# A change to a kernel

A Trainium2 kernel in raw Bass. Each change is traced through the code before it is run; then its result is given, and at the end why.

## The inputs

From the reference program:

~~~python
D_MODEL = 1024
BATCH = 1
SEQ = 1024
DEPTH = 1
DEC_BATCH = 8
DEC_SEQ = 4
PAST_LEN = 1024
PAGE_SIZE = 128
HEAD_DIM = 64
NSA_HEADS = 8
NSA_GROUPS = 2
NSA_HPG = NSA_HEADS // NSA_GROUPS
RET_HEADS = 4
RET_DK = 64
RET_DV = 64
MEM_HEADS = 4
N_MEM = 256
CMP_BLK = 32
CMP_STRIDE = 16
CMP_HID = 256
SLC_BLK = 64
N_SEL = 16
WINDOW = 512
Q_BLK = 128
RET_CHUNK = 128
N_EXPERTS = 32
TOP_K = 4
D_FF = 1024
SWIGLU_LIMIT = 7.0
SWIGLU_ALPHA = 1.702
MOE_BLK = 128
EPS = 1e-6
NEG = -1e30
BIG = 1e9
ROPE_BASE = 10000.0
SLC_RATIO = SLC_BLK // CMP_STRIDE
CMP_OVL = CMP_BLK // CMP_STRIDE - 1
NSA_Q_COLS = NSA_HEADS * HEAD_DIM
NSA_KV_COLS = 2 * NSA_GROUPS * HEAD_DIM
NSA_GATE_COLS = 3 * NSA_HEADS
RET_QK_COLS = RET_HEADS * RET_DK
RET_V_COLS = RET_HEADS * RET_DV
MEM_Q_COLS = MEM_HEADS * HEAD_DIM
SPLIT_SIZES = (NSA_Q_COLS, NSA_KV_COLS, NSA_KV_COLS, NSA_KV_COLS, NSA_GATE_COLS,
               RET_QK_COLS, RET_QK_COLS, RET_V_COLS, RET_V_COLS, MEM_Q_COLS)
~~~

The reference program's inputs, by name, type and shape:

~~~text
x_prompt: float32 [1, 1024, 1024]
x_sample: float32 [8, 4, 1024]
mem_prompt: float32 [1, 256, 1024]
cache_cmp_kv: float32 [1, 80, 128, 2, 2, 64]
cache_slc_kv: float32 [1, 80, 128, 2, 2, 64]
cache_win_kv: float32 [1, 8, 512, 2, 2, 64]
state_ret: float32 [1, 8, 4, 64, 64]
cache_mem_kv: float32 [1, 8, 256, 2, 4, 64]
page_table: int32 [8, 8]
norm1_g: float32 [1, 1024]
w_in: float32 [1, 1024, 2584]
q_norm_g: float32 [1, 64]
k_norm_cmp_g: float32 [1, 64]
k_norm_slc_g: float32 [1, 64]
k_norm_win_g: float32 [1, 64]
cmp_pe_k: float32 [1, 32, 64]
cmp_w1_k: float32 [1, 2048, 256]
cmp_w2_k: float32 [1, 256, 64]
cmp_pe_v: float32 [1, 32, 64]
cmp_w1_v: float32 [1, 2048, 256]
cmp_w2_v: float32 [1, 256, 64]
ret_norm_g: float32 [1, 64]
mem_norm_g: float32 [1, 1024]
w_mem_kv: float32 [1, 1024, 512]
mem_q_norm_g: float32 [1, 64]
mem_k_norm_g: float32 [1, 64]
w_out: float32 [1, 1024, 1024]
norm2_g: float32 [1, 1024]
w_router: float32 [1, 1024, 32]
b_router: float32 [1, 32]
w_up: float32 [1, 32, 1024, 2048]
b_up: float32 [1, 32, 2048]
w_down: float32 [1, 32, 1024, 1024]
b_down: float32 [1, 32, 1024]
~~~

## The kernel

This version passes the check below. Parts that the changes do not touch are left out, as marked.

~~~python
import concourse.bass as bass
from concourse import mybir
from contextlib import ExitStack
ALU = mybir.AluOpType
ACT = mybir.ActivationFunctionType
AX = mybir.AxisListType
F32 = mybir.dt.float32
BF16 = mybir.dt.bfloat16
I32 = mybir.dt.int32
P = 128
D = 1024
KC = D // P
S = 1024
PT = S // P
DB, QS = 8, 4
SR = DB * QS
T = S + SR
NT = PT + 1
HD = 64
G, HPG = 2, 4
# ... lines 21 to 26 left out
NCMP = 63
# ... lines 28 to 32 left out
NE, TOPK, FF = 32, 4, 1024
# ... lines 34 to 40 left out
NG = -(-CAP // 32)
# ... lines 42 to 44 left out
PAD = 32 * NG
TROWS = -(-(T + PAD) // 256) * 256
def shape_tables():
# ... lines 48 to 87 left out
    ds = np.zeros((P, 4, SR))
# ... lines 89 to 112 left out
    at, packed = {}, []
# ... lines 114 to 153 left out
def phase_project(nc, k):
    i, o, at, C = k.i, k.o, k.at, k.C
    NA = NT + MT
    REST = (IN - 2048) // 4
# ... lines 158 to 161 left out
    with ExitStack() as ctx:
# ... lines 163 to 285 left out
        def _(pool):
            for t in range(NA):
                R, zz = rows(t), z[t % 2]
                pool.wait_ge(s_zev, zs(t + 1))
                if t < NT:
# ... lines 291 to 295 left out
                    nc.gpsimd.tensor_copy(k.gate[:R, t, :], zz[:R, CGT:CGT + 24]).then_inc(s_pool, 1)
# ... lines 297 to 306 left out
        def _(pe):
# ... lines 308 to 418 left out
            def keep_clock(n, out=None):
                for _ in range(n):
                    nc.tensor.matmul(sTp[:, 0, :] if out is None else out, ident, ident, start=True, stop=True)
# ... lines 422 to 435 left out
        def _(act):
# ... lines 437 to 444 left out
            def evict_z(t):
# ... lines 446 to 450 left out
                for n, (c0, cn) in enumerate(slices(t)):
# ... lines 452 to 461 left out
                    nc.scalar.copy(zz[:R, c0:c0 + cn], zp[s % 2][:R, :cn]).then_inc(s_zev, 1)
# ... lines 463 to 469 left out
            def evict_sample():
# ... lines 471 to 477 left out
                for n in range(4):
                    nc.scalar.copy(zz[:SR, 512 * n:512 * n + 512], zp[0][32 * n:32 * n + 32, :]).then_inc(s_zev, 1)
                evict_post(t - 1, 2)
                act.wait_ge(s_zmm, zs(t) + 6)
                for n in range(4):
                    c0 = 2048 + REST * n
                    ins = nc.scalar.copy(zz[:SR, c0:c0 + REST], zp[1][32 * n:32 * n + 32, :REST])
                ins.then_inc(s_zev, 2)
# ... lines 486 to 502 left out
            def evict_post(t, step):
# ... lines 504 to 506 left out
                if step == 2:
                    act.wait_ge(s_pt, g + 1)
                    if t >= NT:
                        nc.scalar.copy(k.mkT[:, :, (t - NT) * P:(t - NT + 1) * P], pt[g % 2][:, 0:2, :]).then_inc(s_ptev, 1)
# ... lines 511 to 514 left out
                    nc.scalar.copy(k.ksT[:, tk], q[:, 0, :R])
                    nc.scalar.copy(k.kwT[:, tk], q[:, 1, :R])
                    nc.scalar.activation(k.mqT[:, :, tk], q[:, 2:4, :R], ACT.Copy, scale=gq[:, 1:2]).then_inc(s_ptev, 1)
                if step == 3 and t < NT:
                    act.wait_ge(s_pt, g + 3)
                    nc.scalar.copy(k.rT[:, 0:4, :R], pt[g % 2][:, :, :R]).then_inc(s_ptev, 1)
                    act.wait_ge(s_pt, g + 4)
                    nc.scalar.copy(k.rT[:, 4:6, :R], pt[(g + 1) % 2][:, 0:2, :R]).then_inc(s_ptev, 1)
# ... lines 523 to 536 left out
        def _(dve):
            n_dc = [0]
            def link(ins):
                n_dc[0] += 1
                ins.then_inc(s_dc, 1)
                dve.wait_ge(s_dc, n_dc[0])
# ... lines 543 to 603 left out
            def retention_mask(t):
                dve.wait_ge(s_sT, t + 1)
                own = lambda ap, a: ap.rearrange("p (i a) n -> p a i n", a=2)[:, a]
                for a in range(2):
                    ins = nc.vector.tensor_tensor(own(sTm, a), (sTp, xT[1])[a][:, 0:2, :],
                                                  own(C[:, at["dmaskT"]].rearrange("p (h n) -> p h n", h=4), a), ALU.mult)
                ins.then_inc(s_sTm, 1)
            def retention_out(t):
                dve.wait_ge(s_o, t + 1)
                nc.vector.tensor_copy(k.oret[:, t, :], oR[:, 0:256])
                for pair in range(2):
                    for a in range(2):
                        own = slice(64 * a, 64 * a + 64)
                        state = Rbd[pair][own, own]
                        ins = nc.vector.scalar_tensor_tensor(out=state, in0=state, scalar=C[own, at["decay"]][:, pair:pair + 1],
                                                             in1=oR[own, 256 + 64 * pair:320 + 64 * pair], op0=ALU.mult, op1=ALU.add)
                ins.then_inc(s_R, 1)
# ... lines 621 to 648 left out
def phase_compress(nc, k):
    i, o, at, C, B = k.i, k.o, k.at, k.C, k.B
# ... lines 651 to 654 left out
    with ExitStack() as ctx:
# ... lines 656 to 662 left out
        after = [at_free(2048 * kv, 2048).rearrange("p (s q r x) -> p s q r x", s=2, q=16, r=8) for kv in range(2)]
# ... lines 664 to 702 left out
        s_bp, s_rc, s_tb, s_gn = sem("pe_bias_parts_copied"), sem("s_ret_out_copied"), sem("sample_tables_loaded"), sem("ret_gain_loaded")
# ... lines 704 to 719 left out
        def _(sp):
# ... lines 721 to 725 left out
            sp.dma_start(gain[:], i["ret_norm_g"].broadcast_to([P, HD])).then_inc(s_gn, 16)
# ... lines 727 to 745 left out
        def _(act):
            act.dma_start(k.value_w[0], wv[:, 0:12:2]).then_inc(s_w[1], 16)
            for op, gi, kv, *half in SEQ:
                nb = SRC[gi][1]
                if op == "T":
                    act.wait_ge(s_t, 2 * kv + 2)
                    nc.scalar.copy(by_phase(xT[kv][:, 1, :]), in_order(tp[(2 * kv + 1) % 3])).then_inc(s_te[1], 1)
                if (op, gi, kv) == ("T", 0, 1):
                    for done, value in k.z_stored:
                        act.wait_ge(done, value)
                    for R, ts in ((P, slice(0, PT)), (SR, slice(PT, NT))):
                        nc.scalar.activation(silu[:R, ts], k.rg[:R, ts], ACT.Sigmoid).then_inc(s_sg, 1)
                    load_pages(k, act, 1, BOTH, range(4), ACT_PAGES, s_xa[1])
                if op == "M":
# ... lines 760 to 766 left out
                    else:
# ... lines 768 to 770 left out
                        nc.scalar.copy(middle[n % 2][:], mid[n % 2]).then_inc(s_mc, 1)
# ... lines 772 to 924 left out
        def _(dve):
            n_dc = [0]
            def link(ins):
                n_dc[0] += 1
                ins.then_inc(s_dc, 1)
                dve.wait_ge(s_dc, n_dc[0])
            parts = ((P, slice(0, PT), 0, 4 * PT), (SR, slice(PT, NT), 4 * PT, 4 * NT))
# ... lines 932 to 947 left out
            def turned(kv):
# ... lines 949 to 1005 left out
            def gates():
                dve.wait_ge(s_sg, 2)
                dve.wait_ge(s_gn, 16)
# ... lines 1009 to 1021 left out
            for op, gi, kv, *half in SEQ:
# ... lines 1023 to 1028 left out
                if op == "T":
                    turned(kv)
# ... lines 1031 to 1066 left out
def phase_prompt(nc, k):
    i, o, at, C, B = k.i, k.o, k.at, k.C, k.B
# ... lines 1069 to 1103 left out
    with ExitStack() as ctx:
# ... lines 1105 to 1121 left out
        s_sc, s_nm, s_ex, s_p = sem("scores_done"), sem("neg_max_ready"), sem("exp_done"), sem("p_scaled")
# ... lines 1123 to 1132 left out
        def _(sp):
            for h in range(4):
                own = slice(64 * (h % 2), 64 * (h % 2) + 64)
# ... lines 1136 to 1147 left out
            sp.wait_ge(s_sc, ex_by[-1])
# ... lines 1149 to 1156 left out
        def _(pe):
            ident = C[:, at["ident"]]
            def scores(x):
                kind, qt, c = UNITS[x]
                q = slice(qt * P, qt * P + P)
# ... lines 1162 to 1176 left out
                else:
# ... lines 1178 to 1189 left out
                    else:
# ... lines 1191 to 1195 left out
                        for gg in range(G):
# ... lines 1197 to 1199 left out
                            if gg == 0:
                                mm.then_inc(s_sc, 1)
                mm.then_inc(s_sc, 1)
# ... lines 1203 to 1276 left out
        def _(act):
            def exponentials(x):
# ... lines 1279 to 1286 left out
                if kind == "M":
                    if qt:
                        act.wait_ge(s_t, last_step[("M", qt - 1, 0)] + 1)
                    for h in range(4):
                        c0 = 512 * (h % 2) + 256 * (h // 2)
                        ins = nc.scalar.activation(Pm[:, h, :], t[:, c0:c0 + 256], ACT.Exp, bias=nm[:, r, h:h + 1],
                                                   accum_out=den[:, r, h:h + 1])
                    ins.then_inc(s_ex, 1)
# ... lines 1295 to 1299 left out
                for g in range(G):
# ... lines 1301 to 1303 left out
                    ins = nc.scalar.activation(pbuf(qt, c)[:, g, b:b + w], src, ACT.Exp, bias=nm[:, r, g:g + 1],
                                               accum_out=den[:, r, g:g + 1])
                    if wide(x) or g:
                        ins.then_inc(s_ex, 1)
            def evict(y):
# ... lines 1309 to 1315 left out
                nc.scalar.copy(PTs[y % NPT][:w, 0:n], ptp[y % 2][:w, 0:n]).then_inc(s_te, 1)
            for t in range(NT):
                act.wait_ge(s_rt, t + 1)
                src = op[t % 2][:, 0:2 * P].rearrange("p (m x) -> p m x", m=2)[:, :, :rows(t)]
                nc.scalar.copy(k.mixT[:, 4:6, t * P:t * P + rows(t)], src).then_inc(s_re, 1)
            nc.scalar.activation(k.gate[:, 0:PT, :], k.gate[:, 0:PT, :], ACT.Sigmoid).then_inc(s_sg, 1)
            nc.scalar.activation(k.gate[:SR, PT, :], k.gate[:SR, PT, :], ACT.Sigmoid).then_inc(s_sg, 1)
# ... lines 1323 to 1330 left out
        def _(dve):
            n_dc = [0]
            def link(ins):
                n_dc[0] += 1
                ins.then_inc(s_dc, 1)
                dve.wait_ge(s_dc, n_dc[0])
            def maxima(x):
                kind, qt, c = UNITS[x]
                t, r = sc[x % 2], x % 4
                dve.wait_ge(s_sc, ex_by[x] - wide(x))
# ... lines 1341 to 1343 left out
                if kind == "C":
# ... lines 1345 to 1348 left out
                    ins = nc.vector.tensor_tensor(Pc[:], s3, bc(cst[:, 0, :], NCMP), ALU.add)
                elif kind == "M":
                    ins = red(nm[:, r, :].rearrange("p (i a) -> p a i", a=2), t[:].rearrange("p (a i n) -> p a i n", a=2, i=2))
                elif not wide(x):
                    ins = red(nm[:, r, 0:2], t[:].rearrange("p (g n) -> p g n", g=G)[:, :, 0:width(kind, qt)])
                else:
                    red(nm[:, r, 0:1], sc[0][:, 0:width(kind, qt)]).then_inc(s_nm, 1)
                    dve.wait_ge(s_sc, ex_by[x])
                    ins = red(nm[:, r, 1:2], sc[1][:, 0:width(kind, qt)])
                ins.then_inc(s_nm, 1)
            def scale(x):
# ... lines 1360 to 1362 left out
                if kind == "C":
                    link(nc.vector.tensor_reduce(cst[:, 1, :], Pc[:], AX.X, ALU.add))
                    link(nc.vector.reciprocal(cst[:, 1, :], cst[:, 1, :]))
                    branch = k.gate[:, qt, :].rearrange("p (g c x) -> p c g x", g=G, x=3)[:, :, :, 0]
# ... lines 1367 to 1370 left out
                    ins = nc.vector.tensor_tensor(Pc[:], Pc[:], bc(cst[:, 2, :], NCMP), ALU.mult)
                elif kind == "M":
                    link(nc.vector.reciprocal(rs[:, r, :], den[:, r, :]))
                    ins = nc.vector.tensor_tensor(Pm[:], Pm[:], bc(rs[:, r, :], 256), ALU.mult)
                else:
                    link(nc.vector.reciprocal(rs[:, r, 0:G], den[:, r, 0:G]))
                    w, b = width(kind, qt), base(kind)
                    for g in range(G):
                        p = pbuf(qt, c)[:, g, b:b + w]
                        gt = (g * HPG + c) * 3 + (1 if kind == "L" else 2)
                        ins = nc.vector.tensor_scalar(p, p, rs[:, r, g:g + 1], k.gate[:, qt, gt:gt + 1], ALU.mult, ALU.mult)
                ins.then_inc(s_p, 1)
            def output(n):
                qt = n // 2
                q = slice(qt * P, qt * P + P)
# ... lines 1386 to 1391 left out
            def spread_queries():
                dve.wait_ge(s_qz, 1)
                for st in range(2):
                    for g in range(G):
                        h = slice(64 * g, 64 * g + 64)
# ... lines 1397 to 1399 left out
                for a in range(2):
                    h = slice(64 * a, 64 * a + 64)
# ... lines 1402 to 1432 left out
def load_caches(eng, k, pool):
    for b in range(DB // 2):
        for pg in range(PAGES):
# ... lines 1436 to 1439 left out
            src = k.i["cache_slc_kv"][0, bass.ds(page, 1)].rearrange("o t k g d -> (o t) (k g d)")
# ... lines 1441 to 1448 left out
def load_w_out(eng, k, half, mix_loaded):
    wv = k.i["w_out"][0]
    c0 = slice(half * 512, half * 512 + 512)
# ... lines 1452 to 1455 left out
def phase_sample(nc, k):
    i, o, at, C, B = k.i, k.o, k.at, k.C, k.B
# ... lines 1458 to 1462 left out
    with ExitStack() as ctx:
# ... lines 1464 to 1491 left out
        def load_half(eng, c0, pages, loaded):
            for b in range(NB):
                for pg in pages:
                    n = (NB + b) * PAGES + pg
                    page = eng.value_load(k.pages[0:1, n:n + 1], min_val=0, max_val=i["cache_slc_kv"].shape[1] - 1)
                    src = i["cache_slc_kv"][0, bass.ds(page, 1)].rearrange("o t k g d -> (o t) (k g d)")
# ... lines 1498 to 1527 left out
        def _(pe):
# ... lines 1529 to 1569 left out
            def new_rows(st):
# ... lines 1571 to 1575 left out
                nc.tensor.matmul(sN[:, 128:152], B[:SR, at["rowsel"]][:, st * P:st * P + P], k.gate[:SR, PT, :],
# ... lines 1577 to 1687 left out
        def evict_keys(eng, copy, ch, e):
            for u in range(4):
# ... lines 1690 to 1695 left out
                copy(kT[:, ch % 2, u, :], tp[n % 3][:].rearrange("p a b -> p (a b)")).then_inc(s_te[e], 1)
        @block.scalar
        def _(act):
# ... lines 1699 to 1705 left out
            def turned_p(st):
                act.wait_ge(s_pt, 6 * st + 3)
                nc.scalar.copy(PTs[:, 0, :], tp[1][:].rearrange("p a b -> p (a b)")).then_inc(s_pe[1], 1)
            load_memory(act, k, (6, 7))
            exponential(Pr[:, CM:], sN[:, 64:64 + NCMP], nm[:, 0, 0:1], den[:, 0, 0:1], 1)
            for ch in range(5):
                evict_keys(act, nc.scalar.copy, ch, 1)
# ... lines 1713 to 1722 left out
            for ch in range(5, 8):
                evict_keys(act, nc.scalar.copy, ch, 1)
# ... lines 1725 to 1728 left out
        def _(dve):
            n_dc = [0]
            def link(ins):
                n_dc[0] += 1
                ins.then_inc(s_dc, 1)
                dve.wait_ge(s_dc, n_dc[0])
# ... lines 1735 to 1799 left out
            def mix(st):
                dve.wait_ge(s_ot, 1 if st == 0 else 3)
                for g in range(G):
                    h = slice(64 * g, 64 * g + 64)
# ... lines 1804 to 1835 left out
            for a in range(2):
                h = slice(64 * a, 64 * a + 64)
# ... lines 1838 to 1853 left out
def phase_moe(nc, k):
    i, at, C, B = k.i, k.at, k.C, k.B
    with ExitStack() as ctx:
# ... lines 1857 to 1876 left out
        hot, M = sb("onehot", [P, 2, TOPK, NE]), sb("chosen", [P, NT, NE])
        v8, i8, f8 = sb("top8", [P, 8]), sb("top8_at", [P, 8], mybir.dt.uint32), sb("top4_at", [P, TOPK])
        gd, gs = sb("gate_exp", [P, 2, TOPK]), sb("gate_sum", [P, 2])
        pair = sb("token_gate", [P, PT, TOPK, 2])
        slot, hd = sb("slot", [P, NE]), sb("slot_hot", [P, TOPK, NE])
        dest, pair_s, dest_s = sb("dest", [P, PT, TOPK], I32), sb("token_gate_s", [P, 2]), sb("dest_s", [P, 1], I32)
# ... lines 1883 to 1885 left out
        slots0 = sb("first_slots", [P, 4])
        U = [nat.rearrange("p (h c n) -> p h c n", h=2, c=KC), k.early[:]]
        Dn = mix[:, 0:8 * D].rearrange("p (q c n) -> p q c n", q=2, c=4)
        got, turned = sb("slot_rows", [P, 2, 32, 2]), sb("slot_columns", [P, 2, 2, 32])
        idx, gate = sb("row_index", [P, 8 * NE], I32), k.rT[:].rearrange("p a b -> p (a b)")[:, 0:8 * NE]
        idx_n, gate_n, bu_n = sb("row_index_cur", [P, 4, 8], I32), sb("gates_cur", [P, 2, 8]), sb("b_up_cur", [P, 4, 16])
# ... lines 1892 to 1896 left out
        hT, yT = (old[:, n * KC * PAD:(n + 1) * KC * PAD].rearrange("p (c n) -> p c n", c=KC) for n in range(2))
# ... lines 1898 to 1902 left out
        ones_e, nb, inc, st, over, cap = (row(n) for n in range(6))
# ... lines 1904 to 1909 left out
        up = [op[0][j].rearrange("p (h n) -> p h n", h=2) for j in range(2)]
        dn = [op[1][j] for j in range(2)]
        spread = tp[0][:].rearrange("p a b -> p (a b)")
# ... lines 1913 to 1919 left out
        s_m, s_rk, s_e, s_ge, s_d, s_sc = (sem("chosen_ready"), sem("ranks_done"), sem("gate_diff"), sem("gate_exp_done"),
# ... lines 1921 to 1923 left out
        s_pc, s_fi, s_ri, s_pd = sem("partial_counts"), sem("first_expert_ready"), sem("gate_sum_inverted"), sem("sample_gates_ready")
        s_ct, s_pl, s_or = sem("rows_counted"), sem("places_ready"), sem("order_spread")
        s_b, s_bt, s_bc, s_n = sem("bias_loaded"), sem("bias_transposed"), sem("bias_ready"), sem("order_ready")
        s_u = [sem(f"up_piece_loaded{q}") for q in range(2)]
        s_wd = [sem(f"down_piece_loaded{q}") for q in range(2)]
        s_i0, s_hs = sem("first_slots_loaded"), sem("sample_h_stored")
        s_il, s_io, s_is, s_ix = sem("slots_loaded"), sem("block_slots_loaded"), sem("slots_spread"), sem("row_index_ready")
        s_tu, s_rp, s_gc, s_gn = sem("slots_turned"), sem("slots_replicated"), sem("gate_columns_ready"), sem("gates_cur_ready")
        s_z, s_ov = sem("buffers_zeroed"), sem("overflow_listed")
        s_xg, s_hT = [sem(f"rows_gathered{a}") for a in range(NG)], sem("rowsT_ready")
        s_bu, s_up, s_gl, s_ln, s_sg, s_gm, s_a = (sem("b_up_ready"), sem("up_done"), sem("glu_ready"), sem("lin_ready"),
# ... lines 1935 to 1947 left out
        s_ls, s_li, s_lg, s_le = sem("last_slots_loaded"), sem("last_rows_listed"), sem("last_rows_summed_loaded"), sem("last_rows_stored")
# ... lines 1949 to 1957 left out
        slots = k.slot_dram.rearrange("e r w -> (e r) w")
# ... lines 1959 to 1974 left out
        groups = lambda n: sum(groups_of[:n]) if isinstance(n, int) else 4 * n + (sum(groups_of) - 4 * NE)
        added = lambda n: sum(groups_of[:min(n, LAST)]) if isinstance(n, int) else 4 * n + (sum(groups_of[:LAST]) - 4 * NE)
        gathers = lambda a, n: sum(g > a for g in groups_of[:n]) if isinstance(n, int) else n + (sum(g > a for g in groups_of) - NE)
        block = ctx.enter_context(nc.Block())
        def need(eng, semaphore, value, absorb=False):
            if isinstance(value, int) and value <= 0:
                return
            eng.wait_ge(semaphore, value)
            if absorb and not isinstance(value, int):
# ... lines 1984 to 1995 left out
        def ordered_expert(eng, n):
            at_place = first[0:1, 0:1] if n == 0 else k.order[0:1, PLACES[n]:PLACES[n] + 1]
            return eng.value_load(at_place, min_val=0, max_val=NE - 1)
        def overflow_expert(eng, b):
            return eng.value_load(obe[0:1, bass.ds(b, 1)], min_val=0, max_val=NE - 1)
        def load_first_slots(eng, e, quads):
            src = k.slot_dram[bass.ds(e, 1), 0:P, 0:1].rearrange("o (a j) w -> (o j) a w", j=32)
            with nc.allow_non_contiguous_dma(reason="one list, small"):
                for q in quads:
                    eng.dma_start(slots0[32 * q:32 * q + 32, :].unsqueeze(2), src).then_inc(s_i0, 16)
        def load_slots(eng, h):
            eng.dma_start(got[:, h], k.slot_dram[16 * h:16 * h + 16, 0:256, :].rearrange("e (a i) w -> e a (i w)", i=32)).then_inc(s_il, 16)
        @block.sync
        def _(sp):
            wu = i["w_up"][0].rearrange("e (k p) (h q n) -> e p k h q n", p=P, h=2, q=2)
            wd = i["w_down"][0].rearrange("e (q k p) n -> e p q k n", p=P, q=2)
            pick = lambda ap, e: ap[bass.ds(e, 1)].rearrange("o p k n -> (o p) k n")
# ... lines 2013 to 2021 left out
            def load_up(e, q):
                for h in range(2):
                    sp.dma_start(U[q][:, h], pick(wu[:, :, :, h, q, :], e)).then_inc(s_u[q], 16)
# ... lines 2025 to 2036 left out
            for t in range(PT):
                if t + 2 < NT:
                    load_x(t + 2)
                if t == PT - 1:
                    sp.wait_ge(s_fi, 1)
                    e0 = ordered_expert(sp, 0)
                    load_up(e0, 0)
                sp.wait_ge(s_h, t + 1)
                sp.dma_start(k.acc_dram[t * P:t * P + P, :], x2[t % 2]).then_inc(s_st[t % 2], 16)
                sp.dma_start(k.h_dram[t * P:t * P + P, :], h[t % 2][:]).then_inc(s_st[t % 2], 16)
# ... lines 2047 to 2055 stand in the diff
                sp.wait_ge(s_xg[a], 16)
            load_up(e0, 1)
            for a in range(2, groups_of[0]):
                sp.wait_ge(s_xg[a], 16)
            load_down(e0)
            sp.wait_ge(s_n, 1)
            last = ordered_expert(sp, LAST)
            sp.dma_start(last_slots, k.slot_dram[bass.ds(last, 1), 0:P, :].rearrange("o p w -> (o p) w")).then_inc(s_ls, 16)
            sp.dma_start(last_bias, i["b_down"][0][bass.ds(last, 1), :]).then_inc(s_ls, 16)
            for n in range(1, NE):
                e = ordered_expert(sp, n)
                for q in range(2):
                    sp.wait_ge(s_up, 8 * n + 4 * q - 4)
                    load_up(e, q)
                sp.wait_ge(s_dn, 8 * n)
                load_down(e)
            def body(b):
                start = sp.value_load(obs[0:1, bass.ds(b, 1)], min_val=0, max_val=NE * TROWS - OB)
                need(sp, s_ix, b + NE, absorb=True)
                sp.dma_start(got_o[0:4], slots[bass.ds(start, OB), :].rearrange("(a i) w -> a i w", i=32)).then_inc(s_io, 16)
                e = overflow_expert(sp, b)
                for q in range(2):
                    need(sp, s_up, 8 * (b + NE) + 4 * q - 4)
# ... lines 2079 to 2088 left out
            sp.wait_ge(s_up, 8 * LAST + 4)
# ... lines 2090 to 2099 left out
        def _(pool):
            at_rows = lambda ap: bass.IndirectOffsetOnAxis(ap=ap, axis=0)
            def gather(n, index, ng):
                need(pool, s_hT, groups(n), absorb=True)
                for a in range(ng):
                    nc.gpsimd.indirect_dma_start(out=xg[:, a, :], out_offset=None, in_=h_quarters, in_offset=at_rows(index(a))).then_inc(s_xg[a], 16)
            def add_rows(n, index, ng):
                need(pool, s_acc, added(n) * 16, absorb=True)
                for a in range(ng):
                    need(pool, s_ys, added(n) + a + 1, absorb=True)
                    nc.gpsimd.indirect_dma_start(out=acc_quarters, out_offset=at_rows(index(a)), in_=ysb[:, a, :], in_offset=None,
                                                 compute_op=ALU.add).then_inc(s_acc, 16)
            for t in range(PT):
                pool.wait_ge(s_d, t + 1)
# ... lines 2114 to 2128 stand in the diff
            gather(1, placed(1), groups_of[1])
            pool.wait_ge(s_st[0], 32 * 4 + 64)
            for n in range(LAST):
                add_rows(n, placed(n), groups_of[n])
                if n + 2 < NE:
                    pool.wait_ge(s_ix, n + 3)
# ... lines 2135 to 2137 left out
            nc.gpsimd.indirect_dma_start(out=last_sum, out_offset=None, in_=k.acc_dram, in_offset=at_rows(last_idx[:, 0:1])).then_inc(s_lg, 16)
            pool.wait_ge(s_fin, 16 * NT)
            for h in range(2):
                pool.wait_ge(s_yT, 8 * LAST + 4 * (h + 1))
                half_row = last_sum[:, 512 * h:512 * h + 512]
                nc.gpsimd.indirect_dma_start(out=xp_halves, out_offset=at_rows(last_idx[:, 1 + h:2 + h]), in_=half_row, in_offset=None,
                                             bounds_check=2 * S - 1, oob_is_err=False).then_inc(s_le, 16)
                nc.gpsimd.indirect_dma_start(out=xs_halves, out_offset=at_rows(last_idx[:, 3 + h:4 + h]), in_=half_row, in_offset=None,
                                             bounds_check=2 * SR - 1, oob_is_err=False).then_inc(s_le, 16)
            def body(b):
                index = lambda a: idx_o[:, a:a + 1]
                need(pool, s_ix, b + NE + 1, absorb=True)
                gather(b + NE, index, 4)
                add_rows(b + NE, index, 4)
            def put_back():
                pool.wait_ge(s_pre, 1)
                nc.gpsimd.indirect_dma_start(out=k.acc_dram, out_offset=at_rows(last_idx[:, 0:1]), in_=last_base, in_offset=None).then_inc(s_prd, 16)
# ... lines 2155 to 2157 left out
        def _(pe):
# ... lines 2159 to 2225 left out
            def ranks(t):
                R = rows(t)
                pe.wait_ge(s_m, t + 1)
                if t >= 1:
                    pe.wait_ge(s_d, t)
                nc.tensor.matmul(rk[:R, 0:NE], ones[:, :R], before_me[:, t, :], start=True, stop=False)
                nc.tensor.matmul(rk[:R, 0:NE], B[:, at["before"]][:, :R], M[:, t, :], start=False, stop=True).then_inc(s_rk, 1)
            def keep_clock(n):
                for _ in range(n):
                    nc.tensor.matmul(op[0][0], ident, C[:, 0:512], start=True, stop=True)
# ... lines 2236 to 2246 left out
            for t in range(1, PT):
# ... lines 2248 to 2253 left out
                if t == PT - 1:
                    pe.wait_ge(s_d, t - 2)
# ... lines 2256 to 2276 left out
            pe.wait_ge(s_ss, 2 * PT + 1)
            nc.tensor.matmul(op[1][1][:, 64:65], quarters[:].rearrange("p q j -> p (q j)"), ss[:, PT:PT + 1], start=True, stop=True).then_inc(s_sq, 1)
            router_sample(1)
            keep_clock(2)
# ... lines 2281 to 2287 stand in the diff
                    mm = nc.tensor.matmul(first_list[32 * q:32 * q + 32], column_of[:, t, :], group_of[:, t, :], start=t == 0, stop=t == PT)
            mm.then_inc(s_fl, 1)
            ranks(PT)
            nc.tensor.matmul(op[1][0][:, 0:NE], ones[:], before_me[:, NT, :], start=True, stop=False)
# ... lines 2292 to 2294 left out
            keep_clock(1)
            pe.wait_ge(s_pl, 1)
            nc.tensor.matmul(op[1][1][:, 0:NE], number[:], hot32[:], start=True, stop=True).then_inc(s_or, 1)
            def spread_slots():
                pe.wait_ge(s_tu, 1)
                for q in range(4):
                    mm = nc.tensor.matmul(spread.rearrange("p (w h q j) -> p q h w j", w=2, h=2, q=4)[:, q], rep[:, q, :], turned[:],
                                          start=(q == 0), stop=(q == 3))
                mm.then_inc(s_rp, 1)
            def product(out, weights, rows_in, start, stop):
                if rows_in.shape[1] > PAIRED:
                    return nc.tensor.matmul(out, weights, rows_in, start=start, stop=stop)
                for y in range(2):
# ... lines 2308 to 2316 stand in the diff
                    for h in range(2):
                        w0 = (c % 4) * P
# ... lines 2319 to 2325 stand in the diff
                    pe.wait_ge(s_wd[1], n * 16 + 16)
                    pe.wait_ge(s_yT, n * 8)
                    pe.wait_ge(s_ls, 32)
                    for half_of in range(2):
                        c0 = slice(512 * half_of, 512 * half_of + 512)
                        nc.tensor.matmul(dn[half_of][:], ones[0:1, :], last_bias[:, c0], start=True, stop=False)
                        for kk in range(KC):
                            if half_of == 0:
                                pe.wait_ge(s_a, n * 8 + kk + 1)
                            mm = nc.tensor.matmul(dn[half_of][:], aT[:, kk, :P], Dn[:, kk // 4, kk % 4, c0],
                                                  start=False, stop=(kk == KC - 1))
                        mm.then_inc(s_dn, 4)
                    return
                for d in range(8):
                    if d == 0:
                        need(pe, s_wd[0], n * 16 + 16)
                        need(pe, s_wd[1], n * 16 + 16)
                    need(pe, s_yT, n * 8 + max(d - 1, 0))
                    for kk in range(KC):
                        if d == 0:
# ... lines 2346 to 2352 stand in the diff
        @block.scalar
        def _(act):
            def square(t, n):
                act.wait_ge(s_x2, 2 * t + 1 + n)
# ... lines 2357 to 2364 left out
            def evict(t):
                for y in range(2):
# ... lines 2367 to 2369 left out
                    nc.scalar.copy(hT_e[:, 4 * y:4 * y + 4, :], tp[y][:]).then_inc(s_te, 1)
                if t < PT - 1:
                    act.wait_ge(s_ra, t + 1)
                    nc.scalar.copy(partial, rp[:, P:2 * P]).then_inc(s_rb, 1)
# ... lines 2374 to 2397 left out
            nc.scalar.copy(hT_e[:, 0, :], tp[0][:, 0, :]).then_inc(s_te, 1)
# ... lines 2399 to 2405 left out
            act.wait_ge(s_ri, 1)
            for j in range(TOPK):
                last = nc.scalar.activation(pair_s[SR * j:SR * j + SR, 1:2], gd[:SR, PT % 2, j:j + 1], ACT.Copy,
                                            scale=gs[:SR, PT % 2:PT % 2 + 1])
# ... lines 2410 to 2419 stand in the diff
                    nc.scalar.activation(ysb[:, a, :], ysb[:, a, :], ACT.Copy, scale=gate(a)).then_inc(s_ys, 1)
# ... lines 2421 to 2428 stand in the diff
                nc.scalar.copy(bd[:], k.bdT[:, bass.ds(e * 8, 8)]).then_inc(s_bd, 1)
# ... lines 2430 to 2435 stand in the diff
                if isinstance(n, int) and n == LAST:
                    return
                need(act, s_bd, n + 1)
                need(act, s_yr, added(n), absorb=True)
# ... lines 2440 to 2446 stand in the diff
                    act.wait_ge(s_n, 1)
                body(n, RUN_WIDTHS[n], ordered_expert(act, n), n - 1 if n else None)
            def store_rows(before):
                for m, t in enumerate(ORDER):
# ... lines 2451 to 2458 left out
        def _(dve):
# ... lines 2460 to 2462 left out
            def link(ins):
                n_dc[0] += 1
                ins.then_inc(s_dc, 1)
                dve.wait_ge(s_dc, n_dc[0])
# ... lines 2467 to 2490 left out
            def choose(t):
# ... lines 2492 to 2499 left out
                V.tensor_scalar(gd[:R, t % 2, :], v8[:R, 0:TOPK], v8[:R, 0:1], None, ALU.subtract).then_inc(s_e, 1)
                link(V.tensor_copy(f8[:R], i8[:R, 0:TOPK]))
                link(V.tensor_tensor(hot[:R, t % 2], ex[:R].unsqueeze(1).broadcast_to([R, TOPK, NE]), bc(f8[:R], NE), ALU.is_equal))
# ... lines 2503 to 2508 left out
            def destinations(t):
# ... lines 2510 to 2512 left out
                link(V.tensor_tensor(hd[:R], hot[:R, t % 2], slot[:R].unsqueeze(1).broadcast_to([R, TOPK, NE]), ALU.mult))
                if t < PT:
# ... lines 2515 to 2517 left out
                    V.tensor_scalar(pair[:, t, :, 1], gd[:, t % 2, :], gs[:, t % 2:t % 2 + 1], None, ALU.mult).then_inc(s_d, 1)
                else:
                    with nc.allow_low_precision(reason="whole numbers, summed in float32"):
                        for j in range(TOPK):
                            last = V.tensor_reduce(dest_s[SR * j:SR * j + SR], hd[:SR, j, :], AX.X, ALU.add)
                    last.then_inc(s_d, 1)
# ... lines 2524 to 2533 left out
            def first_columns(e):
                V.tensor_copy(of_first, M[:, :, bass.ds(e, 1)].rearrange("p t o -> p (t o)"))
                V.tensor_copy(before_first, before_me[:, 0:NT, bass.ds(e, 1)].rearrange("p t o -> p (t o)")).then_inc(s_fc, 1)
                link(V.tensor_tensor(tok_first, M[:, :, bass.ds(e, 1)].rearrange("p t o -> p (t o)"), tok_f, ALU.mult))
# ... lines 2538 to 2550 left out
            V.tensor_copy(pair[:, :, :, 0], bc(k.tok[:, 0:PT], TOPK))
            for j in range(TOPK):
                V.tensor_copy(pair_s[SR * j:SR * j + SR, 0:1], k.tok[:SR, PT:NT])
# ... lines 2554 to 2599 left out
            e0 = ordered_expert(dve, 0)
            choose(PT)
            dve.wait_ge(s_m, NT)
            first_columns(e0)
# ... lines 2604 to 2607 left out
            V.tensor_scalar(idx_first, first_list, 4.0, C[:, at["quarter"]], ALU.mult, ALU.add).then_inc(s_fx, 1)
# ... lines 2609 to 2619 left out
            def take_x(n, ng):
                for a in range(ng):
                    need(dve, s_xg[a], 16 * gathers(a, n + 1), absorb=True)
                    V.transpose(hT[:, :, 32 * a:32 * a + 32], xg[:, a, :].rearrange("p (c j) -> p c j", c=KC)).then_inc(s_hT, 1)
# ... lines 2624 to 2628 left out
            def prepare(n, e):
                if n >= 4:
                    dve.wait_ge(s_acc, 16 * added(n - 3))
                V.tensor_copy(idx_n[:, n % 4], idx[:, bass.ds(e * 8, 8)]).then_inc(s_ix, 1)
                V.tensor_copy(bu_n[:, n % 4], k.buT[:, bass.ds(e * 16, 16)]).then_inc(s_bu, 1)
            def body(n, N, bu, behind=None):
                need(dve, s_bu, n + 1)
                last_one = isinstance(n, int) and n == LAST
                if last_one:
                    give_y(behind, groups_of[behind])
                for c in range(8):
                    b = c % 2
                    need(dve, s_up, n * 8 + c + 1)
                    V.tensor_scalar(gl[:, b, :N], up[b][:, 0, :N], bu[:, c:c + 1], LIMIT, ALU.add, ALU.min).then_inc(s_gl, 1)
                    V.tensor_scalar(ln[:, b, :N], up[b][:, 1, :N], bu[:, 8 + c:9 + c], 1.0 - LIMIT, ALU.add, ALU.max).then_inc(s_ln, 1)
                    need(dve, s_sg, n * 8 + c + 1)
                    V.tensor_tensor(gm[:, b, :N], gl[:, b, :N], sg[:, b, :N], ALU.mult).then_inc(s_gm, 1)
# ... lines 2646 to 2651 stand in the diff
                        give_y(behind, groups_of[behind])
# ... lines 2653 to 2658 stand in the diff
                square = lambda ap: ap.unsqueeze(1).broadcast_to([P, NE, NE])
                link(V.tensor_tensor(ob, square(k.key[:]), bc(k.key[:], NE), ALU.is_gt))
                link(V.tensor_reduce(st, ob, AX.X, ALU.add))
                V.tensor_scalar(cap, st, -4.0, 180.0, ALU.mult, ALU.add)
# ... lines 2663 to 2687 left out
            def columns_of(n_is, mine, rows_in, columns, everywhere, index):
                for w in range(2):
                    ins = V.transpose(columns[:, w, :], rows_in[:, :, w])
                ins.then_inc(s_is, 1)
                need(dve, s_is, n_is + 1, absorb=mine)
                for q in range(4):
                    ins = V.tensor_copy(everywhere[32 * q:32 * q + 32], columns[:])
                ins.then_inc(s_is, 1)
                need(dve, s_is, n_is + 2, absorb=mine)
                V.tensor_scalar(index[:], everywhere[:, 0], 4.0, C[:, at["quarter"]], ALU.mult, ALU.add).then_inc(s_ix, 1)
# ... lines 2698 to 2712 left out
                    if loaded > 16:
                        dve.wait_ge(s_fin, 16 * NT)
                    V.tensor_copy(in_order(natural[t][:R]), stored(summed[t][:R])).then_inc(s_nat, 1)
            dve.wait_ge(s_n, 1)
# ... lines 2717 to 2736 stand in the diff
                    overflow_list()
                    last_rows()
            rows_in_order(16, ORDER[5:])
            dve.wait_ge(s_lg, 16)
            link(V.tensor_copy(in_order(last_base), stored(last_sum)))
            for n in range(2):
                c0 = slice(512 * n, 512 * n + 512)
# ... lines 2744 to 2746 left out
            def block_body(b):
# ... lines 2748 to 2752 left out
                V.tensor_copy(bu_o[:], k.buT[:, bass.ds(e * 16, 16)]).then_inc(s_bu, 1)
# ... lines 2754 to 2759 left out
def program(nc, i, o, at):
    k = Ctx()
    k.i, k.o = i, o
    with ExitStack() as ctx:
# ... lines 2764 to 2772 left out
        k.at = {n: slice(a, a + w) for n, (a, w) in at.items()}
# ... lines 2774 to 2777 left out
        k.C = sb("tables_sb", [P, i["tables_a"].shape[1]])
        k.tok = sb("tokens_sb", [P, NT], I32)
        k.logits = sb("logits", [P, 6, NE])
        k.cnt, k.key, k.order = sb("expert_rows", [P, NE]), sb("size_key", [P, NE]), sb("expert_order", [P, NE], I32)
        k.buT, k.bdT = sb("b_up_T", [P, NE * 16]), sb("b_down_T", [P, NE * 8])
        k.early = sb("w_up0", [P, 2, KC, 512])
        with ExitStack() as att:
# ... lines 2785 to 2791 left out
            k.gate = sb("gate", [P, NT, 24])
# ... lines 2793 to 2825 left out
            with ExitStack() as dec:
                k.nat = dec.enter_context(nc.sbuf_tensor("cache_rows", [P, DB // 2, PAGES, 256], F32))
# ... lines 2828 to 2855 left out
def kernel(**inputs):
# ... lines 2857 to 2861 left out
    (tables_a, tables_b), at, tokens, slots = shape_tables()
# ... lines 2863 to 2868 left out
    given["empty_slots"] = slots
# ... lines 2870 to 2877 left out
~~~

## The check

Each version is built for the chip and then run in the instruction-level simulator with its race detector on. The run must end, and the outputs must be finite and agree with the reference within bounds. A version can fail by a data race, a semaphore race, a deadlock, NaN or inf, wrong values, a read of memory that it has not written, or a refusal by the build. The simulator fills memory that was never written with NaN and refuses most reads of bytes that still belong to an earlier tile. The race detector takes semaphore waits and drains, with what follows from them, as order. Queue order serves between TensorE's matmuls and transposes, except in the row-tile case below; on another engine it does not order a compute instruction's write after an earlier compute instruction's read, whatever the distance. It also counts as data races, when nothing orders them, two engines on one PSUM bank and 32-partition quadrant, reads included; two matmuls from different row tiles of one tiling mode into one bank and quadrant; and two Pool instructions in which different Q7 cores both read or both write the same 16 partitions, the cores being counted from each operand's start partition. A wait on an engine's compute instruction covers its earlier compute instructions. Most reads of SBUF or PSUM bytes last written under another tensor's name are refused, padding included.

## Change 1, to the kernel above

~~~diff
--- before.py
+++ after.py
@@ -2047,9 +2047,6 @@
             sp.wait_ge(s_h, NT)
             for b in range(4):
                 sp.dma_start(k.h_dram[S:T, 256 * b:256 * b + 256], h[0][32 * b:32 * b + 32, 0:256]).then_inc(s_hs, 16)
-            sp.wait_ge(s_sc, 16 * (PT * TOPK + 1))
-            load_first_slots(sp, e0, (0, 1))
-            load_slots(sp, 0)
             for b in range(4):
                 sp.dma_start(k.acc_dram[S:T, 256 * b:256 * b + 256], x2[0][32 * b:32 * b + 32, 0:256]).then_inc(s_st[0], 16)
             for a in range(2):
@@ -2114,15 +2111,15 @@
                 for j in range(TOPK):
                     nc.gpsimd.indirect_dma_start(out=slots, out_offset=at_rows(dest[:, t, j:j + 1]),
                                                  in_=pair[:, t, j, :], in_offset=None).then_inc(s_sc, 16)
-            pool.wait_ge(s_d, NT)
-            pool.wait_ge(s_pd, 1)
-            nc.gpsimd.indirect_dma_start(out=slots, out_offset=at_rows(dest_s[:]), in_=pair_s[:], in_offset=None).then_inc(s_sc, 16)
             placed = lambda n: (lambda a: idx_n[:, n % 4, a:a + 1])
             pool.wait_ge(s_st[0], 32 * 4)
             pool.wait_ge(s_st[1], 32 * 4)
             pool.wait_ge(s_hs, 64)
             pool.wait_ge(s_fx, 1)
             gather(0, lambda a: idx_first[:, a:a + 1], groups_of[0])
+            pool.wait_ge(s_d, NT)
+            pool.wait_ge(s_pd, 1)
+            nc.gpsimd.indirect_dma_start(out=slots, out_offset=at_rows(dest_s[:]), in_=pair_s[:], in_offset=None).then_inc(s_sc, 16)
             nc.gpsimd.memset(yT, 0.0)
             nc.gpsimd.memset(got_o[:], 0.0).then_inc(s_z, 1)
             pool.wait_ge(s_ix, 2)
@@ -2281,7 +2278,6 @@
             pe.wait_ge(s_fc, 1)
             nc.tensor.matmul(first_ranks, ones[:], before_first, start=True, stop=False)
             nc.tensor.matmul(first_ranks, B[:, at["before"]], of_first, start=False, stop=True).then_inc(s_fr, 1)
-            keep_clock(3)
             pe.wait_ge(s_fh, 1)
             for t in range(NT):
                 for q in range(4):
@@ -2308,9 +2304,24 @@
                     own = slice(64 * y, 64 * y + 64)
                     mm = nc.tensor.matmul(out[own], weights[:, own], rows_in, start=start, stop=stop)
                 return mm
+            def first_chunks():
+                pe.wait_ge(s_u[0], 32)
+                for side in range(2):
+                    rows_in = slice(64 * side, 64 * side + 64)
+                    pe.wait_ge(s_hT, 2 * side + 2)
+                    for c in range(2):
+                        for h in range(2):
+                            w0 = c * P
+                            for kk in range(KC):
+                                mm = product(up[c][:, h, rows_in], U[0][:, h, kk, w0:w0 + P], hT[:, kk, rows_in], kk == 0, kk == KC - 1)
+                        if side == 1:
+                            mm.then_inc(s_up, 1)
             def expert(n, N):
+                first_one = isinstance(n, int) and n == 0
+                if first_one:
+                    first_chunks()
                 need(pe, s_hT, groups(n + 1))
-                for c in range(8):
+                for c in range(2 if first_one else 0, 8):
                     if c % 4 == 0:
                         need(pe, s_u[c // 4], 32 * n + 32)
                     need(pe, s_ln, n * 8 + max(c - 1, 0))
@@ -2319,7 +2330,7 @@
                         for kk in range(KC):
                             mm = product(up[c % 2][:, h, :N], U[c // 4][:, h, kk, w0:w0 + P], hT[:, kk, :N], kk == 0, kk == KC - 1)
                     mm.then_inc(s_up, 1)
-                    if isinstance(n, int) and n == 0 and c == 0:
+                    if isinstance(n, int) and n == 0 and c == 3:
                         spread_slots()
                 if isinstance(n, int) and n == LAST:
                     pe.wait_ge(s_wd[0], n * 16 + 16)
@@ -2346,7 +2357,7 @@
                             need(pe, s_a, n * 8 + kk + 1)
                         mm = product(dn[d % 2][:, :N], Dn[:, kk // 4, kk % 4, d * P:d * P + P], aT[:, kk, :N], kk == 0, kk == KC - 1)
                     mm.then_inc(s_dn, 1)
-            keep_clock(9)
+            keep_clock(3)
             for n in range(NE):
                 expert(n, RUN_WIDTHS[n])
             overflow(pe, lambda b: expert(b + NE, OB))
@@ -2410,10 +2421,13 @@
             last.then_inc(s_pd, 1)
             nc.scalar.activation(spare[:, 1:2], eps[:], ACT.Sigmoid)
             act.wait_ge(s_sc, 16 * (PT * TOPK + 1))
-            load_first_slots(act, ordered_expert(act, 0), (2, 3))
-            load_slots(act, 1)
-            act.wait_ge(s_ix, 2)
-            nc.scalar.copy(gate, spread[:, 8 * NE:16 * NE]).then_inc(s_gc, 1)
+            load_first_slots(act, ordered_expert(act, 0), range(4))
+            for h_ in range(2):
+                load_slots(act, h_)
+            def gate_columns():
+                act.wait_ge(s_ix, 2)
+                nc.scalar.copy(gate, spread[:, 8 * NE:16 * NE]).then_inc(s_gc, 1)
+                act.wait_ge(s_gc, 1)
             def scaled(n, gate, ng):
                 for a in range(ng):
                     need(act, s_yr, added(n) + a + 1)
@@ -2421,8 +2435,9 @@
             placed = lambda n: (lambda a: gate_n[:, n % 2, a:a + 1])
             def body(n, N, e, behind=None):
                 need(act, s_yT, n * 8)
-                if isinstance(n, int):
-                    nc.scalar.copy(gate_n[:, n % 2], gate[:, bass.ds(e * 8, 8)]).then_inc(s_gn, 1)
+                own_gates = lambda: nc.scalar.copy(gate_n[:, n % 2], gate[:, bass.ds(e * 8, 8)]).then_inc(s_gn, 1)
+                if isinstance(n, int) and n > 0:
+                    own_gates()
                 if isinstance(n, int) and n == LAST:
                     act.wait_ge(s_gn, behind + 1)
                     scaled(behind, placed(behind), groups_of[behind])
@@ -2430,6 +2445,9 @@
                 for c in range(8):
                     need(act, s_gl, n * 8 + c + 1)
                     nc.scalar.activation(sg[:, c % 2, :N], gl[:, c % 2, :N], ACT.Sigmoid, scale=ALPHA).then_inc(s_sg, 1)
+                    if isinstance(n, int) and n == 0 and c == 2:
+                        gate_columns()
+                        own_gates()
                     if behind is not None and c == 2 and n < LAST:
                         act.wait_ge(s_gn, behind + 1)
                         scaled(behind, placed(behind), groups_of[behind])
@@ -2440,7 +2458,6 @@
                 for d in range(8):
                     need(act, s_dn, n * 8 + d + 1)
                     nc.scalar.activation(yT[:, d, :N], dn[d % 2][:, :N], ACT.Identity, bias=bd[:, d:d + 1]).then_inc(s_yT, 1)
-            act.wait_ge(s_gc, 1)
             act.wait_ge(s_z, 1)
             for n in range(NE):
                 if n == 1:
@@ -2646,6 +2663,8 @@
                     need(dve, s_gm, n * 8 + c + 1)
                     V.scalar_tensor_tensor(out=aT[:, c, :N], in0=ln[:, b, :N], scalar=1.0 + LIMIT, in1=gm[:, b, :N],
                                            op0=ALU.min, op1=ALU.mult).then_inc(s_a, 1)
+                    if isinstance(n, int) and n == 0 and c == 2:
+                        row_lists()
                     if last_one and c in (5, 6):
                         rows_in_order(16, (ORDER[0:3], ORDER[3:5])[c - 5])
                     if behind is not None and c == 1 and not last_one:
@@ -2653,6 +2672,18 @@
                         if N < RUN_WIDTHS[behind]:
                             dve.wait_ge(s_yr, added(behind + 1))
                             link(V.memset(yT[:, :, N:RUN_WIDTHS[behind]], 0.0))
+            def row_lists():
+                dve.wait_ge(s_i0, 64)
+                V.tensor_scalar(idx_n[:, 0, 0:4], slots0[:], 4.0, C[:, at["quarter"]], ALU.mult, ALU.add).then_inc(s_ix, 1)
+                dve.wait_ge(s_il, 32)
+                for h_ in range(2):
+                    for w_ in range(2):
+                        ins = V.transpose(turned[:, h_, w_, :], got[:, h_, :, w_])
+                ins.then_inc(s_tu, 1)
+                dve.wait_ge(s_rp, 1)
+                link(V.tensor_scalar(idx[:], spread[:, 0:8 * NE], 4.0, C[:, at["quarter"]], ALU.mult, ALU.add))
+                prepare(1, e1)
+                prepare(2, ordered_expert(dve, 2))
             def overflow_list():
                 V.memset(nb, 0.0)
                 V.memset(ones_e, 1.0)
@@ -2717,20 +2748,10 @@
             e1 = ordered_expert(dve, 1)
             V.tensor_copy(bu_n[:, 0], k.buT[:, bass.ds(e0 * 16, 16)]).then_inc(s_bu, 1)
             take_x(0, groups_of[0])
-            dve.wait_ge(s_i0, 64)
-            V.tensor_scalar(idx_n[:, 0, 0:4], slots0[:], 4.0, C[:, at["quarter"]], ALU.mult, ALU.add).then_inc(s_ix, 1)
-            dve.wait_ge(s_il, 32)
-            for h_ in range(2):
-                for w_ in range(2):
-                    ins = V.transpose(turned[:, h_, w_, :], got[:, h_, :, w_])
-            ins.then_inc(s_tu, 1)
-            dve.wait_ge(s_rp, 1)
-            link(V.tensor_scalar(idx[:], spread[:, 0:8 * NE], 4.0, C[:, at["quarter"]], ALU.mult, ALU.add))
-            prepare(1, e1)
             for n in range(NE):
                 if n:
                     take_x(n, groups_of[n])
-                if n + 2 < NE:
+                if 0 < n < NE - 2:
                     prepare(n + 2, ordered_expert(dve, n + 2))
                 body(n, RUN_WIDTHS[n], bu_n[:, n % 4], n - 1 if n else None)
                 if n == 1:
~~~

### Trace

1. The hunks, in order.
   - SP loses `sp.wait_ge(s_sc, 16 * (PT * TOPK + 1))`, two quarters of `slots0` and `load_slots(sp, 0)`.
   - Pool moves the sample scatter (`dest_s`, `pair_s`, into `slots`) behind `gather(0, ...)`.
   - PE drops `keep_clock(3)`, adds `first_chunks` (`up[0]`, `up[1]`, `U[0]`, `hT`, `s_up`), starts expert 0's loop at c=2, moves `spread_slots` to c==3, and cuts `keep_clock(9)` to 3.
   - ACT issues all slot loads. `gate_columns` and the first `gate_n` copy move into body(0) after c==2, and the outer `s_gc` wait goes.
   - DVE moves the list work into `row_lists`, after c==2 of body(0), with `prepare(1)` and `prepare(2)`. The loop's prepare becomes `0 < n < NE - 2`.

2. Does `row_lists` deadlock with PE and ACT? PE's `first_chunks` raises `s_up` to 1 and 2. At c=2 it needs `s_ln` 1, at c=3 `s_ln` 2, and it gives `s_up` 4 before `spread_slots` waits on `s_tu` 1. DVE at c=2 needs `s_up` 3 and `s_sg` 3, finishes `aT`, then waits on `s_i0` 64 and `s_il` 32, raises `s_tu`, and waits on `s_rp` 1. ACT raises `s_sg` to 3 before `gate_columns` waits on `s_ix` 2, which DVE's `prepare(1)` gives. ACT issued the loads before body(0). No cycle appears.

3. Do the counts still add up? `s_i0` gets four DMAs, 64. `s_il` gets two, 32. `s_ix` becomes 1 with `idx_n[:, 0, 0:4]`, 2 with `prepare(1)` and 3 with `prepare(2)`. Pool waits for 2 before `gather(1)` and for 3 after `add_rows(0)`. The DVE loop resumes with `prepare(3)` at n=1 and ends with `prepare(31)` at n=29, as the former condition did. `s_bu` is 1 before body(0) and 2 before body(1). `s_gn` is 1 after `own_gates` in body(0), and body(1) waits for `behind + 1` = 1 before scaling. All agree.

4. Are `first_chunks` sums right in PSUM? `up[c]` is one bank, 2 x 256 columns. Each (side, h) group runs kk 0 to 7 to its end before another starts. The Trainium skill's PSUM page says a first matmul clears written bits over the whole bank, in the 32-partition quadrants it writes, but not data, so finished groups keep their values. Side 0 reads `hT` columns 0..63 after `s_hT` 2, and side 1 reads 64..127 after `s_hT` 4. The fixed 128 columns fit `slots0`, four columns wide; `groups_of[0]` itself is left out. c=2 rewrites `up[0]` only after `s_ln` 1, hence after DVE's `gl` and `ln` reads of chunk 0. SP reloads `U[0]` at n=1 after `s_up` 4. These close.

5. Is `spread` read by two engines at once? DVE writes `idx` from `spread` under `link`, then `prepare(1)` raises `s_ix` to 2. ACT copies the other half only after that, and waits on `s_gc` before `own_gates` reads `gate`. `spread`, in the bank `tp[0]`, is written by PE before `s_rp`. Closed.

6. Can Pool stall on the moved sample scatter? It waits on `s_d` NT and `s_pd` 1. ACT raises `s_pd` before its `s_sc` wait and before body(0). `s_z` follows the scatter, and ACT waits for it only after issuing its loads. The printed lines show no circle. The first gather takes `idx_first`, built from `first_list`, so it needs no slot list from DRAM.

7. What else rested on SP's removed `s_sc` wait? Every reader of `k.slot_dram` on SP must be listed. Besides the two removed loads, SP issues
   `sp.dma_start(last_slots, k.slot_dram[bass.ds(last, 1), 0:P, :]...)`
   and, in the overflow body, reads `slots[bass.ds(start, OB), :]`. The first comes soon after: SP waits on `s_h` NT, stores, waits on `s_xg[0]` and `s_xg[1]` 16, loads `U[1]`, waits on `s_xg[2..]` 16, calls `load_down(e0)`, waits on `s_n` 1, and then reads.

8. Does any of those waits imply the scatters have landed? The sample scatter is issued by Pool after `gather(0)`, so `s_xg` at 16 does not show it done; the scatter may not yet be issued. Formerly SP itself waited for 16 x 33 = 528 on `s_sc` before reaching this read. The other wait is `s_n`, "order_ready", the expert order. DVE waits for `s_n` before e1, `take_x(0)` and the whole list work, so it cannot depend on `s_i0` or `s_il`, the only printed DVE waits that stand behind ACT's `s_sc` wait. The order derives from counts through `s_pl` and `s_or`, whose PE matmul takes `number` and `hot32`, not slot rows. Its exact producer and the body of `load_down` are left out; no printed wait on that path carries `s_sc` to 528.

9. Do the bytes overlap? The scatter writes rows of `slots`, which is `slot_dram` flattened to (e r), at runtime indices `dest_s`. The read takes rows 0..127 of the expert at place LAST. Its slots are filled by the prompt scatters and by any sample pair routed to it, so the list cannot be right until those land. The prompt scatters have lost their `s_sc` wait on SP as well: they are earlier on Pool's queue than the gather, but the skill's DMA page says two DMAs on one queue are not ordered in their writes, and that the ordering available is the completion semaphore. So a DRAM write and a DRAM read of one tensor stand without order.

10. Does a later wait mend it? PE waits on `s_ls` 32 only for completion of the load, and nothing makes the load start after the writes. The overflow read comes much later, after `s_ix`, whose chain includes ACT's slot loads and thus `s_sc`; that one closes.

11. Weighing. The new PSUM schedule, counts and wait circle hold. The removed wait also guarded `last_slots`, and on the printed lines nothing replaces it. A stale list would give wrong values on some schedules, but the missing order itself is met first by the race detector. The forecast is a data race on `slot_dram` between Pool's slot scatters and SP's load of the last expert's list; the remaining doubt lies in the left-out producer of `s_n`.

Verdict before the run: it fails with a data race (chance of passing: 17 in 100).

### Result

The version failed with a data race.

~~~text
RaceCondition: Single-core race (core 0)
READ(slot_tokens_gates) without proper synchronization with prior op WRITE(slot_tokens_gates) that updates slots_scattered to 528, but this READ only waited on slots_scattered >= 512 since its last clear or decrement (1 increments before that are not counted). Both are SDMA packets (numbered per (queue, engine) ring, over the whole run, in the order their producers registered them): prior is packet #121 on SWDGE queue 0 (qPoolDynamic) engine 1; current is packets on HWDGE queue of SP (qSPDynamicHW) engines 0,1,2,3,4,5,6,7,8,9,10,11,12,13,14,15 (#246 on engine 0): different DMA queues, and noth [cut]
Prior Instruction I-12472 :  PL DMACopy out=[dt.float32@slot_tokens_gates_set:[[2, 40960], [1, 2]]] in=[dt.float32@token_gate_s_set:[[2, 128], [1, 2]], dt.int32@dest_s_set:[[1, 128], [1, 1]], R[Pool_last_index_12470]] queue=qPoolDynamic mode=Copy oob_is_err=True cce_op=AluOpType.bypass single_packet=False ant_dge_precooked=False  update:S[slots_scattered]+=16
Current Instruction I-10897 :  SP DMACopy out=[dt.float32@rT_set+256:[[768, 128], [1, 2]], R64[SP_bcreg0_lo:SP_bcreg0_hi]] in=[dt.float32@slot_tokens_gates_set:R[SP_tmp_10895][[2, 128], [1, 2]], R64[SP_bcreg0_lo:SP_bcreg0_hi]] queue=qSPDynamicHW mode=Copy oob_is_err=True cce_op=AluOpType.bypass single_packet=False ant_dge_precooked=True  update:S[last_slots_loaded]+=16
~~~

## Trying a fix

Steps 7 to 9 found this: `slots_scattered` is `s_sc`, I-12472 the moved sample scatter raising it to 528, and I-10897 SP's `last_slots` load, ordered only to 512. A repair must supply 528 on SP before that load; the old early place would delay stores feeding `gather(0)`.

~~~diff
--- before.py
+++ after.py
@@ -2058,4 +2058,5 @@
             sp.wait_ge(s_n, 1)
             last = ordered_expert(sp, LAST)
+            sp.wait_ge(s_sc, 16 * (PT * TOPK + 1))
             sp.dma_start(last_slots, k.slot_dram[bass.ds(last, 1), 0:P, :].rearrange("o p w -> (o p) w")).then_inc(s_ls, 16)
             sp.dma_start(last_bias, i["b_down"][0][bass.ds(last, 1), :]).then_inc(s_ls, 16)
~~~

The new wait counts all 33 slot scatters at 16 each, so both the `last_slots` load and SP's later overflow reads follow them. Pool reaches the last scatter through `s_d`, `s_pd` and stores SP has already issued, so no circle appears. The remaining risk is a second fault hidden by this one, in the left-out PSUM aliases of `first_chunks` or in `row_lists`; that is smaller than the evidence for the cure. Chance of passing: 84 in 100.

The patched version passed the check.

The run confirms that the 528 wait before `last_slots` closes the race without deadlock; no chip ran it. This cures the fault. `last_bias` and the weight loads after it stand behind that wait too, as they stood behind the old one before change 1. The try says the old place "would delay stores feeding `gather(0)`", but the stores after it, of `x2`, serve Pool's later wait for 32 * 4 + 64. `gather(0)` waits for 32 * 4 and `s_hs`.

## Why change 1 failed

The Trainium skill's DMA page decides this: neither the same engine nor the same queue makes a DMA's read wait for an earlier DMA's write, and the earlier one's full completion count shows that its data has landed. Here the two DMAs are on different queues. Before the change SP waited for that count ahead of its own slot loads, and program order carried it to `last_slots`. On a chip the read could fetch rows of the last expert's list before a sample's pair lands there, giving wrong rows and gates (not run).

The trace in hindsight. The forecast was right, and by the true cause. Steps 7 and 8 decided it.

Step 9 is right that "The prompt scatters have lost their `s_sc` wait on SP as well", but overreaches in counting them as unordered: the message credits the read with 512 = 16 x 32, so only the sample scatter was unordered. Of the printed lines, SP's `s_xg` waits carry that order: they count gathers that Pool issued on the same queue after those 32 scatters. Step 3 says `s_bu` is "2 before body(1)"; `prepare(1)`, `prepare(2)` and `prepare(3)` make it 4, harmlessly.

Step 8 calls `s_i0` and `s_il` "the only printed DVE waits that stand behind ACT's `s_sc` wait", but `s_sg`, which ACT raises in body(0), stands behind it too. DVE waits for it only after `s_n`, so the conclusion holds. Step 8 rested on the left-out producer of `s_n`, and the result settles that it did not carry 528. The patched version passed, so no deadlock or PSUM race showed in the parts that steps 2 to 6 closed.

To carry over. When a change deletes a semaphore wait, check every later access that rested on it, on that engine and on engines that wait for it, to the data of the instructions it counted, and check any producer moved later in the same change.
